# Start-up schedule of the front stage: GpSimd clear order, projection waits on TensorE, and filler matmuls around the modulation transposes

A Trainium2 kernel in raw Bass, reviewed for correctness before it was run.

## The reference

~~~python
import jax, jax.numpy as jnp
from jax import lax
import numpy as np
D_MODEL = 1024
BATCH = 1
SEQ = 128
DEPTH = 1
DEC_BATCH = 1
DEC_SEQ = 1024
PAST_LEN = 128
GRID_W = 64
H_A = 8
DK_A = 128
DV_A = 128
D_QK = H_A * DK_A
D_VA = H_A * DV_A
CHUNK = 64
CONV_K = 4
CONV_PAD_L = 2
D_B = 1024
NB_B = 8
BW_B = D_B // NB_B
LRU_C = 8.0
EPS = 1e-6
OFF_QKV = 2 * D_QK + D_VA
OFF_ZA = OFF_QKV + D_VA
OFF_XB = OFF_ZA + D_B
OFF_ZB = OFF_XB + D_B
IN_COLS = OFF_ZB + 4 * H_A
kernel_name = 'hybrid_gdn_rglru_prefix_diffusion_step'
def rmsnorm(x, w):
    xf = x.astype(jnp.float32)
    y = xf * lax.rsqrt(jnp.mean(xf * xf, axis=-1, keepdims=True) + EPS)
    return (y * w.astype(jnp.float32)).astype(x.dtype)
def l2norm(x):
    xf = x.astype(jnp.float32)
    return xf * lax.rsqrt(jnp.sum(xf * xf, axis=-1, keepdims=True) + EPS)
def dwconv_centred(x, w, b):
    n = x.shape[1]
    xp = jnp.pad(x, ((0, 0), (CONV_PAD_L, CONV_K - 1 - CONV_PAD_L), (0, 0)))
    y = xp[:, 0:n] * w[0]
    for i in range(1, CONV_K):
        y = y + xp[:, i:i + n] * w[i]
    return y + b
def delta_rule_chunked(q, k, v, g, beta, s0):
    b, h, n, dk = q.shape
    dv = v.shape[-1]
    nc = n // CHUNK
    f32 = jnp.float32
    q = (q.astype(f32) * (dk ** -0.5)).reshape(b, h, nc, CHUNK, dk)
    k = k.astype(f32).reshape(b, h, nc, CHUNK, dk)
    v = v.astype(f32).reshape(b, h, nc, CHUNK, dv)
    g = jnp.cumsum(g.astype(f32).reshape(b, h, nc, CHUNK), axis=-1)
    beta = beta.astype(f32).reshape(b, h, nc, CHUNK, 1)
    idx = jnp.arange(CHUNK)
    incl = idx[:, None] >= idx[None, :]
    strict = idx[:, None] > idx[None, :]
    decay = jnp.exp(jnp.where(incl, g[..., :, None] - g[..., None, :], -jnp.inf))
    kb = k * beta
    a_mat = jnp.where(strict, jnp.einsum('bhnik,bhnjk->bhnij', kb, k) * decay, 0.0)
    lower = a_mat + jnp.eye(CHUNK, dtype=f32)
    rhs = jnp.concatenate([v * beta, kb * jnp.exp(g)[..., None]], axis=-1)
    sol = lax.linalg.triangular_solve(lower, rhs, left_side=True, lower=True, unit_diagonal=True)
    u, w = sol[..., :dv], sol[..., dv:]
    qk = jnp.einsum('bhnik,bhnjk->bhnij', q, k) * decay
    qg = q * jnp.exp(g)[..., None]
    g_last = g[..., -1]
    kd = k * jnp.exp(g_last[..., None] - g)[..., None]
    decay_last = jnp.exp(g_last)
    def step(s, xs):
        w_c, u_c, qg_c, qk_c, kd_c, dl_c = xs
        v_new = u_c - jnp.einsum('bhck,bhkv->bhcv', w_c, s)
        o_c = jnp.einsum('bhck,bhkv->bhcv', qg_c, s) + jnp.einsum('bhcj,bhjv->bhcv', qk_c, v_new)
        s = s * dl_c[..., None, None] + jnp.einsum('bhck,bhcv->bhkv', kd_c, v_new)
        return s, o_c
    xs = tuple(jnp.moveaxis(t, 2, 0) for t in (w, u, qg, qk, kd, decay_last))
    s_fin, o = lax.scan(step, s0.astype(f32), xs)
    o = jnp.moveaxis(o, 0, 2).reshape(b, h, n, dv)
    return o, s_fin
def gdn_branch(qkv, z, gate_cols, p, s_f, s_b):
    bsz, n, _ = qkv.shape
    qkv = jax.nn.silu(dwconv_centred(qkv, p['conv_a_w'], p['conv_a_b']))
    q, k, v = jnp.split(qkv, [D_QK, 2 * D_QK], axis=-1)
    heads = lambda t, d: t.reshape(bsz, n, H_A, d).transpose(0, 2, 1, 3)
    q = l2norm(heads(q, DK_A))
    k = l2norm(heads(k, DK_A))
    v = heads(v, DV_A)
    alpha_f, beta_f, alpha_b, beta_b = jnp.split(gate_cols.astype(jnp.float32), 4, axis=-1)
    def gates(a, bt, a_log, dt_bias):
        g = -jnp.exp(a_log.astype(jnp.float32)) * jax.nn.softplus(a + dt_bias.astype(jnp.float32))
        return g.transpose(0, 2, 1), jax.nn.sigmoid(bt).transpose(0, 2, 1)
    g_f, bet_f = gates(alpha_f, beta_f, p['a_log_fwd'], p['dt_bias_fwd'])
    g_b, bet_b = gates(alpha_b, beta_b, p['a_log_bwd'], p['dt_bias_bwd'])
    o_f, sf_new = delta_rule_chunked(q, k, v, g_f, bet_f, s_f)
    flip = lambda t: jnp.flip(t, axis=2)
    o_b, sb_new = delta_rule_chunked(flip(q), flip(k), flip(v), flip(g_b), flip(bet_b), s_b)
    o = rmsnorm(o_f + flip(o_b), p['onorm_a_w'])
    o = o.transpose(0, 2, 1, 3).reshape(bsz, n, D_VA).astype(z.dtype)
    return o * jax.nn.silu(z), sf_new, sb_new
def blockdiag(x, w, b):
    bsz, n, _ = x.shape
    y = jnp.einsum('bnhi,hij->bnhj', x.reshape(bsz, n, NB_B, BW_B), w).reshape(bsz, n, D_B)
    return y + b
def rglru(x, wa, ba, wx, bx, lam, h0):
    f32 = jnp.float32
    xf = x.astype(f32)
    r = jax.nn.sigmoid(blockdiag(xf, wa.astype(f32), ba.astype(f32)))
    ig = jax.nn.sigmoid(blockdiag(xf, wx.astype(f32), bx.astype(f32)))
    log_a = -LRU_C * r * jax.nn.softplus(-lam.astype(f32))
    a = jnp.exp(log_a)
    bx_t = jnp.sqrt(-jnp.expm1(2.0 * log_a)) * (ig * xf)
    bx_t = bx_t.at[:, 0].add(a[:, 0] * h0.astype(f32))
    def comb(left, right):
        a_l, b_l = left
        a_r, b_r = right
        return a_l * a_r, a_r * b_l + b_r
    _, hs = lax.associative_scan(comb, (a, bx_t), axis=1)
    return hs, hs[:, -1]
def lru_branch(xb, z, p, h_f, h_b, col_major):
    bsz, n, _ = xb.shape
    if col_major:
        rows = n // GRID_W
        to_order = lambda t: t.reshape(bsz, rows, GRID_W, -1).transpose(0, 2, 1, 3).reshape(bsz, n, -1)
        from_order = lambda t: t.reshape(bsz, GRID_W, rows, -1).transpose(0, 2, 1, 3).reshape(bsz, n, -1)
    else:
        to_order = lambda t: t
        from_order = lambda t: t
    xc = dwconv_centred(to_order(xb), p['conv_b_w'], p['conv_b_b'])
    hf, hf_last = rglru(xc, p['lru_wa_fwd'], p['lru_ba_fwd'], p['lru_wx_fwd'], p['lru_bx_fwd'],
                       p['lru_lambda_fwd'], h_f)
    hb, hb_last = rglru(jnp.flip(xc, axis=1), p['lru_wa_bwd'], p['lru_ba_bwd'], p['lru_wx_bwd'],
                        p['lru_bx_bwd'], p['lru_lambda_bwd'], h_b)
    hsum = from_order(hf + jnp.flip(hb, axis=1)).astype(z.dtype)
    return hsum * jax.nn.silu(z), hf_last, hb_last
def trunk_layer(x, mod, s_af, s_ab, s_bf, s_bb, col_major, p):
    shift, scale, gate = jnp.split(mod, 3, axis=-1)
    h = rmsnorm(x, p['norm_w']) * (1 + scale) + shift
    proj = h @ p['w_in']
    qkv, z_a, x_b, z_b, gate_cols = jnp.split(proj, [OFF_QKV, OFF_ZA, OFF_XB, OFF_ZB], axis=-1)
    o_a, sfa, sba = gdn_branch(qkv, z_a, gate_cols, p, s_af, s_ab)
    o_b, sfb, sbb = lru_branch(x_b, z_b, p, s_bf, s_bb, col_major)
    pa = o_a @ p['w_proj_a']
    pb = o_b @ p['w_proj_b']
    g_a, g_b = jnp.split(jax.nn.sigmoid(h @ p['w_gate'] + p['b_gate']), 2, axis=-1)
    mixed = (g_a * pa + g_b * pb) @ p['w_out']
    return x + gate * mixed, sfa, sba, sfb, sbb
def setup_inputs(seed: int = 0) -> dict:
    key = jax.random.key(seed)
    ks = iter(jax.random.split(key, 64))
    nk = lambda: next(ks)
    nrm = lambda shape, s: jax.random.normal(nk(), shape, jnp.float32) * s
    L = DEPTH
    dt = jnp.exp(jax.random.uniform(nk(), (L, H_A), jnp.float32, np.log(1e-3), np.log(1e-1)))
    dt2 = jnp.exp(jax.random.uniform(nk(), (L, H_A), jnp.float32, np.log(1e-3), np.log(1e-1)))
    inv_sp = lambda d: d + jnp.log(-jnp.expm1(-d))
    a0 = jax.random.uniform(nk(), (L, D_B), jnp.float32, 0.9, 0.999)
    a1 = jax.random.uniform(nk(), (L, D_B), jnp.float32, 0.9, 0.999)
    logit = lambda a: jnp.log(a) - jnp.log1p(-a)
    return {
        'x_prompt': nrm((BATCH, SEQ, D_MODEL), 1.0),
        'x_sample': nrm((DEC_BATCH, DEC_SEQ, D_MODEL), 1.0),
        'state_a_fwd': nrm((DEC_BATCH, DEPTH, H_A, DK_A, DV_A), 0.5),
        'state_a_bwd': nrm((DEC_BATCH, DEPTH, H_A, DK_A, DV_A), 0.5),
        'state_b_fwd': nrm((DEC_BATCH, DEPTH, D_B), 0.5),
        'state_b_bwd': nrm((DEC_BATCH, DEPTH, D_B), 0.5),
        'c': nrm((DEC_BATCH, D_MODEL), 1.0),
        'c_ctx': nrm((D_MODEL,), 1.0),
        'norm_w': 1.0 + nrm((L, D_MODEL), 0.02),
        'w_mod': nrm((L, D_MODEL, 3 * D_MODEL), 0.5 * D_MODEL ** -0.5),
        'b_mod': nrm((L, 3 * D_MODEL), 0.01),
        'w_in': nrm((L, D_MODEL, IN_COLS), D_MODEL ** -0.5),
        'conv_a_w': nrm((L, CONV_K, OFF_QKV), CONV_K ** -0.5),
        'conv_a_b': nrm((L, OFF_QKV), 0.01),
        'a_log_fwd': jnp.log(jax.random.uniform(nk(), (L, H_A), jnp.float32, 1.0, 16.0)),
        'dt_bias_fwd': inv_sp(dt),
        'a_log_bwd': jnp.log(jax.random.uniform(nk(), (L, H_A), jnp.float32, 1.0, 16.0)),
        'dt_bias_bwd': inv_sp(dt2),
        'onorm_a_w': 1.0 + nrm((L, DV_A), 0.02),
        'conv_b_w': nrm((L, CONV_K, D_B), CONV_K ** -0.5),
        'conv_b_b': nrm((L, D_B), 0.01),
        'lru_wa_fwd': nrm((L, NB_B, BW_B, BW_B), BW_B ** -0.5),
        'lru_ba_fwd': nrm((L, D_B), 0.01),
        'lru_wx_fwd': nrm((L, NB_B, BW_B, BW_B), BW_B ** -0.5),
        'lru_bx_fwd': nrm((L, D_B), 0.01),
        'lru_lambda_fwd': logit(a0),
        'lru_wa_bwd': nrm((L, NB_B, BW_B, BW_B), BW_B ** -0.5),
        'lru_ba_bwd': nrm((L, D_B), 0.01),
        'lru_wx_bwd': nrm((L, NB_B, BW_B, BW_B), BW_B ** -0.5),
        'lru_bx_bwd': nrm((L, D_B), 0.01),
        'lru_lambda_bwd': logit(a1),
        'w_proj_a': nrm((L, D_VA, D_MODEL), D_VA ** -0.5),
        'w_proj_b': nrm((L, D_B, D_MODEL), D_B ** -0.5),
        'w_gate': nrm((L, D_MODEL, 2 * D_MODEL), D_MODEL ** -0.5),
        'b_gate': nrm((L, 2 * D_MODEL), 0.01),
        'w_out': nrm((L, D_MODEL, D_MODEL), D_MODEL ** -0.5),
        'final_norm_w': 1.0 + nrm((D_MODEL,), 0.02),
    }
def reference(x_prompt, x_sample, state_a_fwd, state_a_bwd, state_b_fwd, state_b_bwd, c, c_ctx,
              norm_w, w_mod, b_mod, w_in, conv_a_w, conv_a_b, a_log_fwd, dt_bias_fwd, a_log_bwd,
              dt_bias_bwd, onorm_a_w, conv_b_w, conv_b_b, lru_wa_fwd, lru_ba_fwd, lru_wx_fwd,
              lru_bx_fwd, lru_lambda_fwd, lru_wa_bwd, lru_ba_bwd, lru_wx_bwd, lru_bx_bwd,
              lru_lambda_bwd, w_proj_a, w_proj_b, w_gate, b_gate, w_out, final_norm_w):
    bp = x_prompt.shape[0]
    xp, xs = x_prompt, x_sample
    new_af, new_ab, new_bf, new_bb = [], [], [], []
    for l in range(DEPTH):
        p = {
            'norm_w': norm_w[l], 'w_in': w_in[l], 'conv_a_w': conv_a_w[l], 'conv_a_b': conv_a_b[l],
            'a_log_fwd': a_log_fwd[l], 'dt_bias_fwd': dt_bias_fwd[l],
            'a_log_bwd': a_log_bwd[l], 'dt_bias_bwd': dt_bias_bwd[l], 'onorm_a_w': onorm_a_w[l],
            'conv_b_w': conv_b_w[l], 'conv_b_b': conv_b_b[l],
            'lru_wa_fwd': lru_wa_fwd[l], 'lru_ba_fwd': lru_ba_fwd[l], 'lru_wx_fwd': lru_wx_fwd[l],
            'lru_bx_fwd': lru_bx_fwd[l], 'lru_lambda_fwd': lru_lambda_fwd[l],
            'lru_wa_bwd': lru_wa_bwd[l], 'lru_ba_bwd': lru_ba_bwd[l], 'lru_wx_bwd': lru_wx_bwd[l],
            'lru_bx_bwd': lru_bx_bwd[l], 'lru_lambda_bwd': lru_lambda_bwd[l],
            'w_proj_a': w_proj_a[l], 'w_proj_b': w_proj_b[l], 'w_gate': w_gate[l],
            'b_gate': b_gate[l], 'w_out': w_out[l],
        }
        mod_ctx = (jax.nn.silu(c_ctx) @ w_mod[l] + b_mod[l])[None, None, :]
        mod_lat = (jax.nn.silu(c) @ w_mod[l] + b_mod[l])[:, None, :]
        za = jnp.zeros((bp, H_A, DK_A, DV_A), jnp.float32)
        zb = jnp.zeros((bp, D_B), jnp.float32)
        xp, saf, sab, sbf, sbb = trunk_layer(xp, mod_ctx, za, za, zb, zb, False, p)
        new_af.append(saf.astype(x_prompt.dtype))
        new_ab.append(sab.astype(x_prompt.dtype))
        new_bf.append(sbf.astype(x_prompt.dtype))
        new_bb.append(sbb.astype(x_prompt.dtype))
        xs, _, _, _, _ = trunk_layer(xs, mod_lat, state_a_fwd[:, l], state_a_bwd[:, l],
                                     state_b_fwd[:, l], state_b_bwd[:, l], True, p)
    y_prompt = rmsnorm(xp, final_norm_w)
    y_sample = rmsnorm(xs, final_norm_w)
    new_state_a_fwd = jnp.stack(new_af, axis=1)
    new_state_a_bwd = jnp.stack(new_ab, axis=1)
    new_state_b_fwd = jnp.stack(new_bf, axis=1)
    new_state_b_bwd = jnp.stack(new_bb, axis=1)
    return (y_prompt, y_sample, new_state_a_fwd, new_state_a_bwd, new_state_b_fwd, new_state_b_bwd)
_drawn_inputs = setup_inputs
def setup_inputs(seed=0):
    import zlib
    import numpy as np
    out = dict(_drawn_inputs(seed))
    spreads = {}
    factors = {'state_a_fwd': 3.649,
     'state_a_bwd': 3.41,
     'state_b_fwd': 8.0,
     'state_b_bwd': 8.0,
     'conv_a_b': 4.312,
     'onorm_a_w': 37.614,
     'lru_ba_fwd': 24.826,
     'lru_bx_fwd': 8.0,
     'lru_ba_bwd': 25.688,
     'lru_bx_bwd': 8.0,
     'b_gate': 22.601,
     'final_norm_w': 2.682}
    for name, (base, spread) in spreads.items():
        noise = np.random.default_rng([zlib.crc32(name.encode()), seed]).standard_normal(out[name].shape)
        drawn = base * np.exp(spread * noise) if base else spread * noise
        out[name] = __import__('jax').numpy.asarray(drawn.astype(out[name].dtype))
    for name, factor in factors.items():
        out[name] = (out[name] * factor).astype(out[name].dtype)
    return out
~~~

## The kernel before

This version passed the check below.

Parts that the change does not touch are left out, as marked.

~~~python
from contextlib import ExitStack
import concourse.bass as bass
import numpy as np
from concourse import mybir
F32 = mybir.dt.float32
F32R = mybir.dt.float32r
ALU = mybir.AluOpType
ACT = mybir.ActivationFunctionType
AX = mybir.AxisListType
P = 128
D = 1024
KT = D // P
H = 8
CTX, LAT = 128, 1024
TOK = CTX + LAT
NT = TOK // P
TG = 3
NG = NT // TG
GW = TG * P
DIRS = 2
NI = NT * DIRS
NGD = NG * DIRS
GRID_W = 64
GRID_R = LAT // GRID_W
TAPS, PAD_L = 4, 2
GAP = TAPS - 1
RAW = PAD_L + CTX + GAP + LAT + 1
CONV = RAW - GAP
LAT0 = CTX + GAP
EPS = 1e-6
LRU_C = 8.0
PA_CONV = 0
PA_NORM = 120
PB = 128
PB_LRU = PB
PB_GATE = PB + 88
PB_ONORM = PB + 104
PC = 256
NLP = 11
G_NEGCUM, G_BETA, G_EXPCUM, G_EXPREST, G_EXPALL = range(5)
GR_NEGCUM, GR_EXPCUM = range(2)
HT = H * NT
# ... lines 43 to 48 left out
M_TRIU, M_TRIL, M_STRIU, M_STRIL, M_ID, M_ONE = 0, 1, 2, 3, 4, 5
NM = M_ONE + 1
class Resident:
    def __init__(self, nc, ctx):
        sb = lambda name, shape, dt=F32: ctx.enter_context(nc.sbuf_tensor(name, shape, dt))
        self.ident = sb("ident", [P, P + 1])
        self.par = sb("par", [P, 3 * P])
        with nc.sbuf_tensor("xt", [P, KT, TOK], F32) as self.xt:
            pass
        self.hhi = sb("h_hi", [P, KT, TOK], F32R)
        self.hlo = sb("h_lo", [P, KT, TOK], F32R)
        self.gates = None
        self.rate = sb("lru_rate", [P, 2, DIRS, H])
# ... lines 62 to 64 left out
class Shared:
    def __init__(self, nc, ctx):
        sb = lambda name, shape, dt=F32: ctx.enter_context(nc.sbuf_tensor(name, shape, dt))
# ... lines 68 to 70 left out
        with nc.sbuf_tensor("o_w_hi4", [P, D], F32R) as self.hi4, nc.sbuf_tensor("o_w_lo4", [P, D], F32R) as self.lo4:
# ... lines 72 to 76 left out
        self.sems = {n: nc.alloc_semaphore("s_" + n) for n in ("w_in0", "w_in1", "gw_in", "oa_store", "st_store")}
# ... lines 78 to 83 left out
def split_product(pe, out, hi, lo, rhi, rlo, k, last, stop=True):
    pe.matmul(out, hi, rhi, start=(k == 0), stop=False)
    pe.matmul(out, hi, rlo, start=False, stop=False)
    return pe.matmul(out, lo, rhi, start=False, stop=(last and stop))
def keep_busy(pe, out, ident, n):
    for _ in range(n):
        pe.matmul(out, ident, ident, start=True, stop=True)
def evacuate_lru(act, rows, src, q):
    g = q % NG
# ... lines 93 to 103 left out
def front_stage(nc, R, A, oa, rows, decay_rows, gate_rows, W):
    with ExitStack() as ctx:
        sb = lambda name, shape, dt=F32: ctx.enter_context(nc.sbuf_tensor(name, shape, dt))
        sems = []
        def sem(name):
            sems.append(nc.alloc_semaphore(name))
            return sems[-1]
        B = 32
        Q = P // B
        BB = B * B
# ... lines 114 to 126 left out
        with nc.sbuf_tensor("wg_hi", [P, KT, 4 * H], F32R) as wghi, nc.sbuf_tensor("wg_lo", [P, KT, 4 * H], F32R) as wglo:
# ... lines 128 to 147 left out
        NL = len(wlast)
# ... lines 149 to 174 left out
        bank = [ctx.enter_context(nc.psum_tensor(f"db{i}", [P, 512], F32)) for i in range(8)]
# ... lines 176 to 182 left out
        NF = NG + 1
# ... lines 184 to 186 left out
        S = {n: sem("d_" + n) for n in (
            "w_in", "w_hi", "w_lo",  "proj_mm", "proj_out", "clear", "taps", "tap0", "silu", "sq_q", "ssq_mm", "ssq",
            "kt", "ssk", "kn", "ssk4", "nc", "root", "kk", "u", "bf", "bb", "bin", "uz", "x_set", "sol", "t1", "t2",
            "w1d", "w1p", "w2c", "w2p", "w_lod", "tz", "vt_mm", "vt", "kq_mm", "kqt", "mt", "mt_out", "it", "it_out", "eg_in",
            "qg", "gr_in", "dsel", "dexp", "st_in", "p1", "vnu", "p2", "vk", "vn", "p3", "st", "st0", "ov",
            "consts_in", "rows_in", "small_in", "rows_zero", "c_in", "c_t", "c_done", "sil_c_t", "silu_c", "ident_in", "wm0", "wm1",
            "wm2", "wm3", "x0", "x1", "x2", "x3", "wg_in", "mod_row2", "rows_t", "par_done", "mod_k", "mod_row", "mod_t", "mod", "x_sq", "x_ms", "x_rstd", "x_n", "x_t",
            "x_e", "wg_hi", "wg_lo", "h_f", "h_hi", "h_lo", "g_mm", "g_row", "g_t", "g_copy", "act_exp", "dve_w", "act_ln",
            "act_th", "gates_raw", "beta", "cum_mm", "cum_exp", "dec_t", "dec_copy", "dec_out", "gl_in0", "gl_in1", "gl_in2", "gl_mm",
            "gl_copy", "gl_bias", "gl_row", "gl_out", "o0", "osq", "osum", "ro", "kacc", "z2", "ot", "fin", "own", "tap_x", "xtaps")}
# ... lines 197 to 219 left out
        NW, NX = 4, 4
        B_SHIFT, B_SCALE = PC + 32, PC + 40
        order = lambda h, s: 3 * h + ((0, 2, 1)[s] if h == 0 else s)
        QKV = (1, 2, 0)
        PRE, PERW = 3, 4
        X1 = PRE + PERW * (H - 1) + 3
        STEPS = NT
# ... lines 227 to 231 left out
        def low_done(eng, j):
# ... lines 233 to 237 left out
            else:
                eng.wait_ge(S["w_lod"], 2 * h + c - 1)
        def proj_bank(gi):
            return bank[{NG: 1, NG + 1: 6, NG + 2: 7, 2 * NG: 0}.get(gi, 6 + gi % 2)]
        x_bank = lambda t, a: bank[6 - t % 2 * 2 + a]
        def step_tile(s, d):
# ... lines 244 to 249 left out
        def _(sp):
# ... lines 251 to 272 left out
            def mod_load(n):
                if n >= NW:
                    sp.wait_ge(S["mod_k"], n - NW + 1)
                sp.dma_start(wmod[n % NW], A["w_mod"][0, n // 2 * P:(n // 2 + 1) * P, n % 2 * D:(n % 2 + 1) * D]
                             ).then_inc(S[f"wm{n % NW}"], 16)
# ... lines 278 to 330 left out
                    gate_rows_in(range(3, KT))
                    sp.wait_ge(S["gl_mm"], KT)
                    sp.dma_start(wlast[1][0:2, :], A["b_mod"][0:1, 2 * D:3 * D].broadcast_to([2, D])
                                 ).then_inc(S["gl_bias"], 16)
                else:
                    if h:
                        store_branch(h - 1)
                    load(block_of(h, 3))
                if not last:
                    sp.wait_ge(S["kqt"], (h + 1) * NG * DIRS)
                    decay_in(h + 1)
                sp.wait_ge(S["w2c"], (h + 1) * 4)
                sp.wait_ge(S["w2p"], (h + 1) * 4)
                sp.wait_ge(S["t1"], h + 1)
                for d in range(DIRS):
                    src = decay_rows[GR_EXPCUM * DIRS + d, h * NT + 1:(h + 1) * NT, :].rearrange("t p -> (t p)")
                    sp.dma_start(qg[:, d, 1:NT, :].rearrange("p t c -> p (t c)"),
                                 src.unsqueeze(0).broadcast_to([P, LAT])).then_inc(S["eg_in"], 16)
                if not last:
                    load(block_of(h + 1, 0))
                else:
                    load(X1)
                    sp.wait_ge(S["w1d"], H * 2)
                    sp.wait_ge(S["w1p"], H * 2)
                    sp.dma_start(W.wst[:, 1], A["w_gate"][0].rearrange("(k p) n -> p k n", p=P)[:, :, 0:P]
                                 ).then_inc(W.sems["w_in0"], 16)
                    sp.wait_ge(S["kqt"], H * NG * DIRS)
                    gate_weights_in(sp, A, W, 0)
                    sp.wait_ge(S["gl_row"], 2)
                    sp.dma_start(gate_rows, wlast[0][0:2, :]).then_inc(S["gl_out"], 16)
                sp.wait_ge(S["st0"], (h + 1) * DIRS)
                for d, name in enumerate(("new_af", "new_ab")):
                    sp.dma_start(A[name][0, 0, h], state0[:, d, :]).then_inc(S["st_store"], 16)
            low_done(sp, X1)
            sp.dma_start(W.wst[:, 0], w_in[:, :, 5 * D + P:5 * D + 2 * P]).then_inc(W.sems["w_in1"], 16)
            store_branch(H - 1)
            sp.wait_ge(S["gl_out"], 16)
        @block.gpsimd
        def _(pool):
            pool.memset(rows_in_, 0.0).then_inc(S["rows_zero"], 1)
            pool.memset(half[:, 0, :], -0.5).then_inc(S["clear"], 1)
            pool.memset(half[:, 1, :], 0.5).then_inc(S["clear"], 1)
            pool.wait_ge(S["clear"], 2)
            for t in range(NT):
                pool.wait_ge(S["x_sq"], t + 1)
                pool.tensor_scalar(ms[:, t:t + 1], ss[:, t:t + 1], 1.0 / D, EPS, ALU.mult, ALU.add).then_inc(S["x_ms"], 1)
                pool.wait_ge(S["x_ms"], t + 1)
                pool.tensor_tensor(rstd[:, t:t + 1], ms[:, t:t + 1], half[:, 0, t:t + 1], ALU.pow
                                   ).then_inc(S["x_rstd"], 1)
            for padded in row:
                pool.memset(padded[:, 0:PAD_L], 0.0)
                pool.memset(padded[:, PAD_L + CTX:PAD_L + CTX + GAP], 0.0)
                pool.memset(padded[:, RAW - 1:RAW], 0.0).then_inc(S["clear"], 1)
            def low(j):
                pool.wait_ge(S["w_hi"], j + 1)
                pool.tensor_tensor(wlo[:, j % 2], wst[:, :, :], whi[:, j % 2].bitcast(F32),
                                   ALU.subtract).then_inc(S["w_lo"], 1)
            def select_decays(h):
                for d in range(DIRS):
                    ds_ = slice(d * NT, (d + 1) * NT)
                    pool.wait_ge(S["gr_in"], (h + 1) * DIRS * 16)
                    pool.affine_select(out=dt[:, ds_, :], in_=dt[:, ds_, :], compare_op=ALU.is_ge, fill=1e30, base=0,
                                       pattern=[[0, NT], [1 - 2 * d, P]], channel_multiplier=2 * d - 1
                                       ).then_inc(S["dsel"], 1)
            def set_identity(h):
                if h:
                    pool.wait_ge(S["ov"], h * STEPS * DIRS)
                else:
                    pool.wait_ge(S["cum_mm"], 3)
                    pool.wait_ge(S["beta"], 1)
                pool.memset(xmat, 0.0).then_inc(S["x_set"], 1)
                pool.wait_ge(S["x_set"], 2 * h + 1)
                pool.memset(xmat[:, 0:BB:B + 1], 1.0).then_inc(S["x_set"], 1)
            def clear_tail(h):
                pool.memset(temp[:, 0:BB].rearrange("p (b n) -> p b n", n=B)[:, :, NI:B], 0.0).then_inc(S["tz"], 1)
            low(0)
            low(1)
            low(2)
            pool.wait_ge(S["x_t"], NT)
            pool.wait_ge(S["wg_lo"], 1)
            pool.memset(w1[:, :, :], 0.0).then_inc(S["clear"], 1)
            pool.memset(w2[:, :, :], 0.0).then_inc(S["clear"], 1)
            pool.wait_ge(S["mod_k"], 2 * KT)
            clear_tail(0)
            low(3)
            select_decays(0)
            for h in range(H):
                last = h == H - 1
                set_identity(h)
                pool.wait_ge(S["ssk4"], h + 1)
                pool.tensor_tensor(root[:, :], ssk4[:, :], half[:, 1, :], ALU.pow).then_inc(S["root"], 1)
                pool.wait_ge(S["root"], 2 * h + 1)
                pool.tensor_scalar(root[:, :], root[:, :], -1.0, None, ALU.mult).then_inc(S["root"], 1)
                if h:
                    pool.wait_ge(S["osum"], h)
                    pool.tensor_tensor(ro[:, :], osum[:, :], half[:, 0, :], ALU.pow).then_inc(S["ro"], 1)
                low(block_of(h, 1))
                pool.wait_ge(S["bf"], (h + 1) * Q)
                pool.wait_ge(S["bb"], (h + 1) * Q)
                low_done(pool, block_of(h, 1))
                pool.wait_ge(S["ro"], h)
                for b in range(Q):
                    bs = slice(b * B, (b + 1) * B)
                    pool.memset(umat[bs, :, bs], 0.0).then_inc(S["uz"], 1)
                pool.wait_ge(S["uz"], (h + 1) * Q)
                pool.wait_ge(S["t2"], h + 1)
                def second_blocks(dst, src_, sem, half, ns):
                    for b in range(2, Q):
                        bs = slice(b * B, (b + 1) * B)
                        pool.tensor_copy(dst[bs, ns, bs], src_[bs, :].rearrange("p (b n) -> p n b", n=B)[:, ns, :]
                                         ).then_inc(S[sem], 1)
                    pool.wait_ge(S[sem], half)
                second_blocks(w2, amat, "w2p", 4 * h + 2, slice(0, NT))
                pool.wait_ge(S["t1"], h + 1)
                second_blocks(w1, temp, "w1p", 2 * h + 2, slice(0, NI))
                second_blocks(w2, amat, "w2p", 4 * h + 4, slice(NT, NI))
                if not last:
                    select_decays(h + 1)
                    pool.wait_ge(S["w1d"], (h + 1) * 2)
                    clear_tail(h + 1)
                    low(block_of(h + 1, 0))
                else:
                    low(X1)
            pool.wait_ge(S["osum"], H)
            pool.tensor_tensor(ro[:, :], osum[:, :], half[:, 0, :], ALU.pow).then_inc(S["ro"], 1)
        @block.scalar
        def _(act):
            def high(j):
                act.wait_ge(S["w_in"], 16 * j + 16)
                if j >= 2:
                    act.wait_ge(S["proj_mm"], (j - 1) * NG)
                act.activation(whi[:, j % 2], wst[:, :, :], ACT.Copy).then_inc(S["w_hi"], 1)
            def evac(j, g, dst):
                gi = j * NG + g
                act.wait_ge(S["proj_mm"], gi + 1)
                for at, lo, hi in spans(g):
                    ins = act.activation(dst[:, at:at + hi - lo], proj_bank(gi)[:, lo:hi], ACT.Copy)
                ins.then_inc(S["proj_out"], 1)
            def evac_lru(j, g, q):
                gi = j * NG + g
                act.wait_ge(S["proj_mm"], gi + 1)
                evacuate_lru(act, rows, bank[6 + gi % 2], q).then_inc(S["proj_out"], 1)
            def next_key(h, g):
                if g == 0:
                    act.wait_ge(S["taps"], order(h, 1) + 1)
                if h == H - 1:
                    evac_lru(block_of(h, 0), g, g)
                else:
                    evac(block_of(h, 0), g, row_of(h, 0))
            def next_value(h, g):
                if g == 0:
                    act.wait_ge(S["taps"], 3 * h + 3)
                if h == H - 1:
                    evac_lru(block_of(h, 1), g, NG + g)
                else:
                    evac(block_of(h, 1), g, row_of(h, 1))
            def next_query(h, g):
                if h == H - 1:
                    return
                if g == 0:
                    act.wait_ge(S["fin"], h * NF)
                evac(block_of(h, 2), g, row_of(h, 2))
# ... lines 493 to 499 left out
            def first_tap(h, s):
                dst, c, src = (k2[:, h % 2, :], v2[:, :], q2[:, :])[s], QKV[s], row_of(h - 1, s)
                par = lambda a: R.par[:, PA_CONV + (a * 3 + c) * H + h:PA_CONV + (a * 3 + c) * H + h + 1]
                act.wait_ge(S["proj_out"], (block_of(h - 1, s) + 1) * NG)
                if s == 0 and h >= 2:
                    act.wait_ge(S["ov"], (h - 1) * STEPS * DIRS)
# ... lines 506 to 535 left out
            def z_silu(h):
                act.wait_ge(S["proj_out"], (block_of(h, 3) + 1) * NG)
                z = row_of(h, 3)[:, PAD_L:PAD_L + CONV]
                act.activation(z, z, ACT.Silu).then_inc(S["z2"], 1)
            act.dma_start(R.ident[:, :], A["consts"][:, M_ID * P:(M_ID + 1) * P + 1]).then_inc(S["ident_in"], 16)
            act.wait_ge(S["c_done"], 1)
            act.activation(sct[:, :], craw[:, :, :].rearrange("p a k -> p (a k)"), ACT.Tanh, scale=0.5
# ... lines 543 to 559 left out
            high(1)
            act.wait_ge(S["mod_k"], 2 * KT)
            for i in (2, 3):
                act.activation(modrow[:, i * 512:(i + 1) * 512], bank[i][0:2, :], ACT.Copy).then_inc(S["mod_row2"], 1)
# ... lines 564 to 571 left out
            for g in range(NG):
                act.wait_ge(S["proj_mm"], g + 1)
                for at, lo, hi in spans(g):
                    ins = act.activation(row_of(-1, 0)[:, at:at + hi - lo], bank[2 + g][:, lo:hi], ACT.Copy)
                ins.then_inc(S["proj_out"], 1)
            high(2)
            evac(1, 0, row_of(-1, 2))
# ... lines 579 to 672 left out
                                       ).then_inc(S["mt_out"], 1)
                first_blocks(slice(0, NT))
                rows_out(0)
                first_blocks(slice(NT, NI))
                rows_out(1)
                next_query(h, 2)
                def back_out(level, d):
                    width = level * B
                    dst = (w1, w2)[d]
                    prow = (3 - level) * B if d == 0 else (level - 1) * B
                    irow = prow if d == 0 else level * B
                    col = (4 - level) * B if d == 0 else 0
                    parts = ((0, NT),) if level == 1 else ((0, 5), (5, NT))
                    for p, (t0, t1) in enumerate(parts):
                        act.wait_ge(S["it"], h * 10 + (0, 2, 6)[level - 1] + d * len(parts) + p + 1)
                        act.activation(dst[irow:irow + B, d * NT + t0:d * NT + t1, col:col + width],
                                       back_bank(level, d, p)[prow:prow + B, 0:(t1 - t0) * width].rearrange(
                                           "p (t c) -> p t c", c=width), ACT.Copy).then_inc(S["it_out"], 1)
                back_out(1, 0)
                back_out(1, 1)
                if not last:
                    silu(h + 1, 0)
                back_out(2, 0)
                back_out(2, 1)
                z_out(h, 0)
                back_out(3, 0)
                back_out(3, 1)
                high(X1 if last else block_of(h + 1, 0))
                for s in range(STEPS):
                    for d in range(DIRS):
                        t = step_tile(s, d)
                        if s < STEPS - 1:
                            act.wait_ge(S["vk"], (h * (STEPS - 1) + s) * DIRS + d + 1)
                        else:
                            act.wait_ge(S["p2"], (h * STEPS + s) * DIRS + d + 1)
                        if s or h:
                            act.wait_ge(S["ov"], (h * STEPS + s - 1) * DIRS + d + 1)
                        act.activation(vn[:, d, :], bank[3 + 2 * d][:, 0:P], ACT.Copy, scale=ncol[:, d, t:t + 1]
                                       ).then_inc(S["vn"], 1)
                    if s == 0:
                        for d in range(DIRS):
                            act.wait_ge(S["p3"], h * (STEPS - 1) * DIRS + d + 1)
                            if h:
                                act.wait_ge(S["st_store"], h * 16 * DIRS)
                            act.activation(state0[:, d, :], bank[2 + 2 * d][:, P:2 * P], ACT.Copy).then_inc(S["st0"], 1)
                        act.wait_ge(S["ov"], (h * STEPS + 1) * DIRS)
                        act.activation(kacc[:, 0, :], bank[0][:, 0:P], ACT.Copy).then_inc(S["o0"], 1)
                    if not last:
                        if s == 0:
                            first_tap(h + 1, 2)
                        elif s == 1:
                            silu(h + 1, 1)
                        elif s == 4:
                            silu(h + 1, 2)
                        elif s == 5:
                            square_q(h + 1)
                        for n in range(*((0, 0), (0, 2), (2, 7), (7, 13), (13, NI))[max(s - 4, 0)]):
                            decays(h + 1, n)
                    if s == STEPS // 2:
                        z_out(h, 1)
                    elif s == STEPS - 1:
                        z_out(h, 2)
            branch_sums(H - 1)
            z_silu(H - 1)
            branch_scale(H - 1)
            act.wait_ge(S["xtaps"], 1)
            for g in range(2):
                evac_lru(X1, g, g)
        @block.tensor
        def _(pe):
            ident = R.ident[:, 0:P]
            ones = R.ident[:, P:P + 1]
            def project(j, g, ks=range(KT)):
                gi = j * NG + g
                if ks[0] == 0:
                    if g == 0:
                        low_done(pe, j)
                    if gi > NG:
                        pe.wait_ge(S["proj_out"], gi - 1 if gi > NG + 2 else NG)
                ts = slice(g * GW, (g + 1) * GW)
                for k in ks:
                    mm = split_product(pe, proj_bank(gi)[:, 0:GW], whi[:, j % 2, k, :], wlo[:, j % 2, k, :],
                                       R.hhi[:, k, ts], R.hlo[:, k, ts], k, k == KT - 1)
                if ks[-1] == KT - 1:
                    mm.then_inc(S["proj_mm"], 1)
            def turned(out, src, g):
                for t in range(TG * g, TG * (g + 1)):
                    mm = pe.transpose(out[:, t % TG * P:(t % TG + 1) * P], src(t), ident)
                return mm
            def branch_turned(h, g, out):
                if g == 0:
                    pe.wait_ge(S["kacc"], (h + 1) * NT)
                turned(out, lambda t: kacc[:, t, :], g).then_inc(S["ot"], 1)
            pe.wait_ge(S["ident_in"], 16)
            pe.wait_ge(S["c_in"], 32)
            pe.transpose(bank[4][:, 0:2 * KT], crow, R.ident[0:2 * KT, 0:2 * KT]).then_inc(S["c_t"], 1)
            keep_busy(pe, bank[7][:, 0:P], ident, 9)
            pe.wait_ge(S["silu_c"], 1)
            for t in range(KT):
                for n in range(2 * t, 2 * t + 2):
                    pe.wait_ge(S[f"wm{n % NW}"], 16 * (n // NW + 1))
                    for m in range(2):
                        mm = pe.matmul(bank[n % 2 * 2 + m][0:2, :], sc[:, :, t], wmod[n % NW][:, m * 512:(m + 1) * 512],
                                       start=(t == 0), stop=(t == KT - 1))
                    mm.then_inc(S["mod_k"], 1)
                if t == 6:
                    pe.wait_ge(S["rows_in"], 16 * len(sources))
                    pe.wait_ge(S["x_e"], NT - 1)
                    pe.wait_ge(S["c_done"], 1)
                    for j in range(3):
                        mm = pe.transpose(bank[4][:, j * P:(j + 1) * P], rows_in_[:, j, :], ident)
                    mm.then_inc(S["rows_t"], 1)
                for n in range(2 * t, min(2 * t + 2, NT)):
                    if n >= 2:
                        pe.wait_ge(S["x_e"], n - 1)
                    pe.wait_ge(S["x_n"], n + 1)
                    for k in range(KT):
                        mm = pe.transpose(x_bank(n, k // 4)[:, (k % 4) * P:(k % 4 + 1) * P],
                                          xn[n % 2][:, k * P:(k + 1) * P], ident)
                    mm.then_inc(S["x_t"], 1)
            for i in range(2 * KT):
                if i % 4 == 0:
                    pe.wait_ge(S["mod_row" if i < KT else "mod_row2"], i % KT // 4 + 1)
                mm = pe.transpose(bank[5][:, 2 * i:2 * i + 2], modrow[:, i * P:(i + 1) * P], R.ident[0:2, 0:2])
            mm.then_inc(S["mod_t"], 1)
            keep_busy(pe, bank[0][:, 0:P], ident, 5)
            pe.wait_ge(S["x_e"], NT)
            pe.wait_ge(S["mod"], 2)
            pe.wait_ge(S["par_done"], 1)
            low_done(pe, 0)
            pe.wait_ge(S["wg_lo"], 1)
            for k in range(KT):
                pe.wait_ge(S["h_hi"], k + 1)
                for g in range(NG):
                    ts = slice(g * GW, (g + 1) * GW)
                    pe.matmul(bank[2 + g][:, 0:GW], whi[:, 0, k, :], R.hhi[:, k, ts], start=(k == 0), stop=False)
                    pe.matmul(bank[2 + g][:, 0:GW], wlo[:, 0, k, :], R.hhi[:, k, ts], start=False, stop=False)
                pe.wait_ge(S["h_lo"], k + 1)
                for g in range(NG):
                    ts = slice(g * GW, (g + 1) * GW)
                    mm = pe.matmul(bank[2 + g][:, 0:GW], whi[:, 0, k, :], R.hlo[:, k, ts], start=False, stop=(k == KT - 1))
                    if k == KT - 1:
                        mm.then_inc(S["proj_mm"], 1)
                for g in range(NG):
                    ts = slice(g * GW, (g + 1) * GW)
                    mm = split_product(pe, bank[5 + g][0:4 * H, 0:GW], wghi[:, k, :], wglo[:, k, :], R.hhi[:, k, ts],
                                       R.hlo[:, k, ts], k, k == KT - 1)
            mm.then_inc(S["g_mm"], 1)
            project(1, 0)
            pe.wait_ge(S["g_row"], NG)
            for t in range(NT):
                mm = pe.transpose(bank[0][:, t * 4 * H:(t + 1) * 4 * H], gfeat[:, t * P:(t + 1) * P],
                                  R.ident[0:4 * H, 0:4 * H])
            mm.then_inc(S["g_t"], 1)
            project(1, 1)
            project(1, 2)
            pe.wait_ge(S["g_copy"], 1)
            project(2, 0, range(0, 4))
            pe.wait_ge(S["consts_in"], 16 * len(consts))
            pe.wait_ge(S["gates_raw"], 3)
            pe.wait_ge(S["proj_out"], NG)
            tri_at = lambda m: tri[:, m * P:(m + 1) * P]
            sums = ((tri_at(M_TRIU), tri_at(M_TRIL)), (tri_at(M_STRIL), tri_at(M_STRIU)), (ones_, ones_))
            for n, pair in enumerate(sums):
                for d in range(DIRS):
                    mm = pe.matmul(bank[2 + n][:, d * HT:(d + 1) * HT], pair[d],
                                   gam[:, d].rearrange("p h t -> p (h t)"), start=True, stop=True)
                mm.then_inc(S["cum_mm"], 1)
            project(2, 0, range(4, KT))
            pe.wait_ge(S["cum_exp"], 2)
            pe.wait_ge(S["proj_out"], NG + 1)
            for a, kind in enumerate((G_NEGCUM, G_EXPCUM)):
                for d in range(DIRS):
                    mm = pe.transpose(bank[1][0:HT, (2 * a + d) * P:(2 * a + d + 1) * P],
                                      R.gates[:, kind, d].rearrange("p h t -> p (h t)"), ident)
            mm.then_inc(S["dec_t"], 1)
            project(2, 1)
            project(2, 2)
            pe.wait_ge(S["cum_exp"], 4)
            for h in range(H):
                last = h == H - 1
                key = lambda t: k2[:, h % 2, tile_at(t):tile_at(t) + P]
                query = lambda t: q2[:, tile_at(t):tile_at(t) + P]
                value = lambda t: v2[:, tile_at(t):tile_at(t) + P]
                pe.wait_ge(S["sq_q"], h + 1)
                for t in range(NT):
                    mm = pe.matmul(bank[5][:, t:t + 1], cb_[:, tile_at(t):tile_at(t) + P], ones, start=True, stop=True)
                mm.then_inc(S["ssq_mm"], 1)
                for g in range(NG):
                    turned(bank[2 + g], key, g).then_inc(S["kt"], 1)
                def gram(g, at):
                    for t in range(TG * g, TG * (g + 1)):
                        mm = pe.matmul(at[:, t % TG * P:(t % TG + 1) * P], key(t), key(t), start=True, stop=True)
                    mm.then_inc(S["kk"], 1)
                if h == 0:
                    project(block_of(h, 0), 0)
                pe.wait_ge(S["ssq"], h + 1)
                gram(0, bank[5])
                project(block_of(h, 0), 0 if h else 1)
                pe.wait_ge(S["kn"], h * NG + 1)
                gram(1, bank[2])
                pe.wait_ge(S["kn"], h * NG + 2)
                gram(2, bank[3])
# ... lines 876 to 900 left out
                else:
                    pe.wait_ge(S["proj_out"], block_of(h, 3) * NG)
                    for k in range(KT):
                        pe.wait_ge(S[f"gl_in{k % NL}"], 16 * (k // NL + 1))
# ... lines 905 to 1017 left out
        def _(dve):
# ... lines 1019 to 1023 left out
            def conv(h, s, taps):
# ... lines 1025 to 1027 left out
                for a in taps:
                    if a == 1 and h:
                        dve.wait_ge(S["tap0"], 3 * (h - 1) + s + 1)
                    if a == 0:
                        dve.wait_ge(S["proj_out"], (j + 1) * NG)
                        ins = dve.tensor_scalar(dst, src[:, 0:CONV], par(0), par(4), ALU.mult, ALU.add)
                    else:
# ... lines 1035 to 1040 left out
            def lru_tap(a):
                par = lambda at: R.par[:, PB_LRU + at * H:PB_LRU + at * H + 1]
                if a == 0:
                    dve.wait_ge(S["proj_out"], (block_of(H - 1, 0) + 1) * NG)
                    dve.wait_ge(S["kqt"], H * NG * DIRS)
                    ins = dve.tensor_scalar(W.xc, rows[:, 0, 0:CONV], par(0), par(4), ALU.mult, ALU.add)
# ... lines 1047 to 1055 left out
            def branch_out(h, g):
                dve.wait_ge(S["z2"], h + 1)
                dve.wait_ge(S["ot"], h * NG + g + 1)
                for at, lo, hi in spans(g):
                    dve.scalar_tensor_tensor(out=cc[:, g * GW + lo:g * GW + hi], in0=bank[(3, 0, 1)[g]][:, lo:hi],
                                             scalar=R.par[:, PB_ONORM:PB_ONORM + 1], in1=row_of(h, 3)[:, at:at + hi - lo],
                                             op0=ALU.mult, op1=ALU.mult).then_inc(S["fin"], 1)
            def low(j):
                dve.wait_ge(S["w_hi"], j + 1)
                dve.tensor_tensor(wlo[:, j % 2], wst[:, :, :], whi[:, j % 2].bitcast(F32),
# ... lines 1066 to 1088 left out
            dve.tensor_tensor(wglo[:, :, :], wg, wghi[:, :, :].bitcast(F32), ALU.subtract).then_inc(S["wg_lo"], 1)
            dve.wait_ge(S["mod_k"], 2 * KT)
            for i in range(2):
                dve.tensor_copy(modrow[:, i * 512:(i + 1) * 512], bank[i][0:2, :]).then_inc(S["mod_row"], 1)
# ... lines 1093 to 1102 left out
            def low_rows(k):
                dve.wait_ge(S["h_hi"], k + 1)
                dve.tensor_tensor(R.hlo[:, k, :], hf[:, k % 2, :], R.hhi[:, k, :].bitcast(F32), ALU.subtract
                                  ).then_inc(S["h_lo"], 1)
            for k in range(KT):
                if k >= 2:
                    dve.wait_ge(S["h_lo"], k - 1)
                for a, ts in ((0, slice(0, CTX)), (1, slice(CTX, TOK))):
                    ins = dve.tensor_scalar(hf[:, k % 2, ts], xt[:, k, ts], gain[:, a, k:k + 1], shift[:, a, k:k + 1],
# ... lines 1112 to 1168 left out
            for h in range(H):
# ... lines 1170 to 1222 left out
                for k in range(B - 1):
                    solve(k)
                    if not last and k == 12:
                        low(block_of(h, 2))
                    elif h and k in (13, 14, 15):
                        branch_out(h - 1, k - 13)
                    elif k == 26:
                        low(block_of(h, 3))
                dve.transpose(out=amat.rearrange("p (c n) -> p c n", n=B),
                              in_=xmat.rearrange("p (i c) -> p c i", c=B)).then_inc(S["t2"], 1)
# ... lines 1233 to 1295 left out
def tail_stage(nc, R, A, oa, ob, gb, gate_rows, rows, W):
    with ExitStack() as ctx:
        sb = lambda name, shape, dt=F32: ctx.enter_context(nc.sbuf_tensor(name, shape, dt))
        sems = []
        def sem(name):
            sems.append(nc.alloc_semaphore(name))
# ... lines 1302 to 1304 left out
        with nc.sbuf_tensor("l_tg", [P, 4, CONV], F32) as tg:
# ... lines 1306 to 1309 left out
        with ExitStack() as early:
            eb = lambda name, shape, dt=F32R: early.enter_context(nc.sbuf_tensor(name, shape, dt))
# ... lines 1312 to 1316 left out
        with ExitStack() as early:
            eb = lambda name, shape: early.enter_context(nc.sbuf_tensor(name, shape, F32))
# ... lines 1319 to 1323 left out
        NMORE = KT - 4
# ... lines 1325 to 1333 left out
        bank = [ctx.enter_context(nc.psum_tensor(f"mb{i}", [P, 512], F32)) for i in range(8)]
        raw, zraw = rows[:, 0, :], rows[:, 1, 0:TOK]
        NO = 3
# ... lines 1337 to 1341 left out
        HALF = D // 2
        GN = 386
        groups = tuple((min(g * GN, CONV - CONV % 2 + 1 - 384) if g == NG - 1 else g * GN, 384 if g == NG - 1 else GN)
                       for g in range(NG))
        NGATE = 4 * NG
        S = {n: sem("t_" + n) for n in (
# ... lines 1348 to 1370 left out
        FIRST_A = len(blocks)
        FIRST_B = FIRST_A + KT
        blocks += [("a", k) for k in range(KT)] + [("b", k) for k in range(KT)]
        NB = len(blocks)
# ... lines 1375 to 1684 left out
        def _(pe):
# ... lines 1686 to 1725 left out
            for p in range(FIRST_A, NB):
                if p == FIRST_A + 2:
# ... lines 1728 to 1730 left out
                    pe.transpose(b[0:DIRS * H, 0:P], R.newb[:, :, :].rearrange("p d h -> p (d h)"),
                                 R.ident[:, 0:P]).then_inc(S["nb_t"], 1)
                    used[b.name] = ("nb", 1)
                project(p)
# ... lines 1735 to 1901 left out
def build(nc, A):
    oa = nc.dram_tensor("branch_a", (D, TOK), F32, kind="Internal").ap()
    ob = nc.dram_tensor("branch_b", (D, TOK), F32, kind="Internal").ap()
    gb = nc.dram_tensor("merge_gates_b", (D, TOK), F32, kind="Internal").ap()
    decay_rows = nc.dram_tensor("decay_rows", (2 * DIRS, HT, P), F32, kind="Internal").ap()
    gate_rows = nc.dram_tensor("gate_rows", (2, D), F32, kind="Internal").ap()
    with ExitStack() as ctx:
        R = Resident(nc, ctx)
        rows = ctx.enter_context(nc.sbuf_tensor("padded_rows", [P, 2, RAW], F32))
        W = Shared(nc, ctx)
        front_stage(nc, R, A, oa, rows, decay_rows, gate_rows, W)
        tail_stage(nc, R, A, oa, ob, gb, gate_rows, rows, W)
_INS = ["x_prompt", "x_sample", "state_a_fwd", "state_a_bwd", "state_b_fwd", "state_b_bwd", "c", "c_ctx", "norm_w",
# ... lines 1915 to 1918 left out
_OUTS = [("y_prompt", (1, CTX, D)), ("y_sample", (1, LAT, D)), ("new_af", (1, 1, H, P, P)), ("new_ab", (1, 1, H, P, P)),
         ("new_bf", (1, 1, D)), ("new_bb", (1, 1, D))]
def kernel(**inputs):
# ... lines 1922 to 1925 left out
    for name in _INS:
        a = np.ascontiguousarray(inputs[name])
        arrays[f"in_{name}"] = a
        args[name] = nc.dram_tensor(f"in_{name}", a.shape, mybir.dt.from_np(a.dtype), kind="ExternalInput").ap()
    arrays["in_consts"] = constants()
    args["consts"] = nc.dram_tensor("in_consts", (P, NM * P), F32, kind="ExternalInput").ap()
    for name, shape in _OUTS:
        args[name] = nc.dram_tensor(f"out_{name}", shape, F32, kind="ExternalOutput").ap()
# ... lines 1934 to 1937 left out
~~~

## The change

The change tightens the start of the front stage. GpSimd clears `w1` and `w2` while the normalised rows are still being made, instead of after the third weight split. Projection groups 4 to 6 stop waiting for evacuations whose banks they do not reuse. Extra throw-away identity matmuls keep TensorE active while it waits for the modulation rows and the first normalised rows.

~~~diff
--- before.py
+++ after.py
@@ -404,15 +404,16 @@
             def clear_tail(h):
                 pool.memset(temp[:, 0:BB].rearrange("p (b n) -> p b n", n=B)[:, :, NI:B], 0.0).then_inc(S["tz"], 1)
             low(0)
             low(1)
-            low(2)
             pool.wait_ge(S["x_t"], NT)
             pool.wait_ge(S["wg_lo"], 1)
+            pool.wait_ge(S["mod_k"], 2 * KT)
+            pool.wait_ge(S["h_lo"], 3)
             pool.memset(w1[:, :, :], 0.0).then_inc(S["clear"], 1)
             pool.memset(w2[:, :, :], 0.0).then_inc(S["clear"], 1)
-            pool.wait_ge(S["mod_k"], 2 * KT)
             clear_tail(0)
+            low(2)
             low(3)
             select_decays(0)
             for h in range(H):
                 last = h == H - 1
@@ -746,10 +747,10 @@
                 gi = j * NG + g
                 if ks[0] == 0:
                     if g == 0:
                         low_done(pe, j)
-                    if gi > NG:
-                        pe.wait_ge(S["proj_out"], gi - 1 if gi > NG + 2 else NG)
+                    if gi > 2 * NG:
+                        pe.wait_ge(S["proj_out"], gi - 1)
                 ts = slice(g * GW, (g + 1) * GW)
                 for k in ks:
                     mm = split_product(pe, proj_bank(gi)[:, 0:GW], whi[:, j % 2, k, :], wlo[:, j % 2, k, :],
                                        R.hhi[:, k, ts], R.hlo[:, k, ts], k, k == KT - 1)
@@ -789,14 +790,15 @@
                     for k in range(KT):
                         mm = pe.transpose(x_bank(n, k // 4)[:, (k % 4) * P:(k % 4 + 1) * P],
                                           xn[n % 2][:, k * P:(k + 1) * P], ident)
                     mm.then_inc(S["x_t"], 1)
+            keep_busy(pe, bank[4][:, 3 * P:4 * P], ident, 4)
             for i in range(2 * KT):
                 if i % 4 == 0:
                     pe.wait_ge(S["mod_row" if i < KT else "mod_row2"], i % KT // 4 + 1)
                 mm = pe.transpose(bank[5][:, 2 * i:2 * i + 2], modrow[:, i * P:(i + 1) * P], R.ident[0:2, 0:2])
             mm.then_inc(S["mod_t"], 1)
-            keep_busy(pe, bank[0][:, 0:P], ident, 5)
+            keep_busy(pe, bank[0][:, 0:P], ident, 12)
             pe.wait_ge(S["x_e"], NT)
             pe.wait_ge(S["mod"], 2)
             pe.wait_ge(S["par_done"], 1)
             low_done(pe, 0)
~~~

## The check

The check is the build for the chip, then a run in the instruction-level simulator with its race detector on. The run must end, and the outputs must be finite and agree with the reference within bounds. The ways it can end:

A. it passes
B. a data race: two accesses to the same memory (SBUF, PSUM or DRAM) that nothing orders, a PSUM bank conflict among them
C. a semaphore race: a wait that different increments can meet, or an increment or clear that is not ordered with a wait and can change what the wait sees
D. deadlock or hang: instructions wait on each other for ever, whether the build finds the cycle, the simulator stops, or the run times out
E. NaN or inf turns up in an output or on the way
F. wrong values: finite, but they differ from the reference by more than the check allows
G. a read of memory that was never written or still holds another tile's data, or an access out of bounds
H. the build refuses the kernel: no space, an operand or instruction that the hardware rules do not allow, or a check of the builder such as low-precision accumulation
I. the chip stops the program with an error

## The review, before the run

**Filler matmuls in bank 4 (least trusted).** The new line is `keep_busy(pe, bank[4][:, 3 * P:4 * P], ident, 4)`. It comes right after the modulation loop.

At `t == 6` the same loop transposes the parameter rows into `bank[4][:, j * P:(j + 1) * P]` for j = 0..2 and signals `rows_t`. Another engine then copies columns 0..383 to `R.par` and signals `par_done`. TensorE first waits with `pe.wait_ge(S["par_done"], 1)` well after the new filler.

Between `rows_t` and the filler, TensorE waits only on `wm2` and `wm3`. Those are weight loads gated by TensorE's own `mod_k`, so no visible edge runs from the parameter copy to the filler.

The columns are disjoint: 384..511 against 0..383. The bank and all four quadrants are the same. The Trainium skill, "PSUM — Partial Sum Buffer", says a TensorE write and another engine's read of one bank and quadrant collide even at different columns.

The other fillers avoid this. Bank 7 is used while the `c_t` result sits in bank 4. Bank 0 is used only after `mod_row` reached 2.

The one escape is a copy placed after a wait on `mod_t`, since TensorE finishes the filler before those transposes. The copy's line is not shown. Signalling rows at `t == 6` suggests an early copy.

The filler's `start=True` clears written-bits in bank 4 but not data. No accumulation is open there, so values survive.

**Projection waits.** Before, gi = 4 and 5 waited for `proj_out` 3, and gi = 6 waited for 5. Now the first wait is at gi = 7.
- gi = 4 and 5 use banks 6 and 7. These last held gate features, and `pe.wait_ge(S["g_row"], NG)` precedes both.
- gi = 6 uses bank 0, which held the gate transposes. `pe.wait_ge(S["g_copy"], 1)` precedes it.
- gi = 7 returns to bank 7 (gi = 5) and waits for 6. gi = 8 returns to bank 6 and waits for 7. Safe.
- The cumulative sums overwrite banks 2 to 4 after their own `pe.wait_ge(S["proj_out"], NG)`. The decay transposes reuse bank 1 after `NG + 1`. Both waits remain.
- `whi[:, 0]` for j = 2 is replaced only after `proj_mm` 3, and `low_done(pe, 2)` still guards its use.

**GpSimd order.** `low(2)` waits for `w_hi` 3, so it used to place the clears after `proj_mm` 3. Now the clears need `x_t` 9, `wg_lo` 1, `mod_k` 16 and `h_lo` 3.

`h_lo` 3 implies that the modulation transposes and everything earlier on VectorE are done. `hf` is live until `h_lo` 8. It has 2 × 1152 elements, the same size as `w1`, so an overlay would race. The allocations are hidden. However, the old explicit `x_t` and `wg_lo` waits were already implied by `low(2)`. They read like the complete list for `w1` and `w2` from an earlier order.

**Deadlock.** `h_lo` 3 needs ScalarE past `high(1)`, the modulation rows and VectorE. GpSimd's part of that is its first three memsets, `low(0)` and the `rstd` loop, all issued earlier. No cycle.

**Counts.** `clear`, `tz` and `w_lo` keep their totals. `w_lo` still rises in order for j = 0..3, and `w_lo` 3 follows `w_hi` 3, so `wlo[:, 0]` is free by then.

**Longer bank 0 filler.** Twelve matmuls instead of five, after `mod_row` reached 2 and before the gate transposes. TensorE is the only user in that window. Safe.

**Numerics, shapes and space.** No result expression changes. The filler output is 128 × 128 in one bank, and no allocation is added.

The doubt that remains is the unordered sharing of bank 4. Disjoint columns save it only if the detector compares bytes rather than banks.

Chances: A 0.37, B 0.52, C 0.02, D 0.03, E 0.01, F 0.02, G 0.01, H 0.01, I 0.01.

Forecast: B.

## The result

The version failed with a data race.

~~~text
PsumBankConflict: PSUM bank conflict (core 0): DVE READ(db4) and the earlier PE WRITE(db4) both use PSUM bank 4, partitions 0-31, and nothing orders them: the earlier instruction is PE instruction #121 and engine DVE is only synchronized with PE instructions through #113. Two engines may not access one 2048-byte PSUM bank within the same 32-partition quadrant at the same time, reads included and whether or not their bytes overlap (here partitions 0-127 on PE and 0-127 on DVE): the bank is one single-ported RAM per partition and the hardware does not arbitrate. On trn2 the NEFF runs to completion and NRT reports TRAINIUM_NC_ERROR_TYPE_PSUM_COLLISION (NRT_EXEC_COMPLETED_WITH_ERR, code 1004), a colliding read can return corrupted data and a colliding Activation or DVE write is mostly dropped; measured for every pairing of a PE write, an Activation read or write and a DVE read or write in one block, clean across quadrants and across banks. Order the two with a semaphore wait, or put them on different banks. (neuron-cc's scheduler fences such pairs, in a pass concourse does not run; Tile serializes the accesses to each PSUM bank.)
Prior Instruction I-3103 :  PE Matmult out=[dt.float32@db4_set+384:[[512, 128], [1, 128]]] in=[dt.float32@ident_set:[[129, 128], [1, 128]], dt.float32@ident_set:[[129, 128], [1, 128]]] start_tensor_calc=True stop_tensor_calc=True tile_size=(128, 128) tile_position=(0, 0) 
Current Instruction I-8553 : DVE TensorCopy wait:S[d_rows_t]>=1 out=[dt.float32@par_set:[[384, 128], [1, 384]]] in=[dt.float32@db4_set:[[512, 128], [1, 384]]]  update:S[d_par_done]++1
~~~

## The repair

A later version passed the same check. Against the failing version:

~~~diff
--- before.py
+++ after.py
@@ -785,18 +785,19 @@
                     mm.then_inc(S["rows_t"], 1)
                 for n in range(2 * t, min(2 * t + 2, NT)):
                     if n >= 2:
                         pe.wait_ge(S["x_e"], n - 1)
                     pe.wait_ge(S["x_n"], n + 1)
                     for k in range(KT):
                         mm = pe.transpose(x_bank(n, k // 4)[:, (k % 4) * P:(k % 4 + 1) * P],
                                           xn[n % 2][:, k * P:(k + 1) * P], ident)
                     mm.then_inc(S["x_t"], 1)
+            pe.wait_ge(S["par_done"], 1)
             keep_busy(pe, bank[4][:, 3 * P:4 * P], ident, 4)
             for i in range(2 * KT):
                 if i % 4 == 0:
                     pe.wait_ge(S["mod_row" if i < KT else "mod_row2"], i % KT // 4 + 1)
                 mm = pe.transpose(bank[5][:, 2 * i:2 * i + 2], modrow[:, i * P:(i + 1) * P], R.ident[0:2, 0:2])
             mm.then_inc(S["mod_t"], 1)
             keep_busy(pe, bank[0][:, 0:P], ident, 12)
             pe.wait_ge(S["x_e"], NT)
             pe.wait_ge(S["mod"], 2)
~~~

## Why

**The fault.** The added line `keep_busy(pe, bank[4][:, 3 * P:4 * P], ident, 4)` writes PSUM bank 4 while VectorE may still have to read it. Inside the modulation loop, at `t == 6`, TensorE transposes the parameter rows into `bank[4][:, j * P:(j + 1) * P]` for j = 0..2, columns 0 to 383, and the last transpose raises `rows_t`. VectorE copies those columns to `par`. The tool prints that copy with `wait:S[d_rows_t]>=1` and `update:S[d_par_done]++1`.

**What TensorE does meanwhile.** At `t == 7` it waits on `wm2` and `wm3`, and runs four matmuls into banks 0 to 3. No normalised tile is left to transpose, because `range(2 * t, min(2 * t + 2, NT))` is empty from `t == 5` on. Then it starts the filler. The first TensorE wait on `par_done` stands further down, after the modulation transposes and the bank 0 filler. So no edge leads from the copy to the filler.

**The instruction numbers agree.** TensorE's matrix instructions, counted in code order:
- 1 transpose for `c_t` and 9 fillers in bank 7: 10.
- 4 matmuls in each of `t` = 0..6: 28, making 38.
- 8 transposes for each of the nine x tiles: 72, making 110.
- 3 transposes of the parameter rows: 113.
- 4 matmuls at `t == 7`: 117.
- 4 fillers in bank 4: 121.

The copy's wait on `rows_t` therefore covers TensorE through #113, as the message says, and #121 is the last of the four new fillers. Since `mod_k` reaches 16 at #117, the copy also comes before VectorE's wait `dve.wait_ge(S["mod_k"], 2 * KT)`.

The columns do not overlap: the filler starts at `db4_set+384` and the copy reads 384 columns from 0. That does not help. Both span partitions 0-127 of one bank, and the rule goes by bank and quadrant.

**The repair.** It adds one line, `pe.wait_ge(S["par_done"], 1)`, just before the filler. The copy itself increments `par_done`, so its read is complete before any filler writes bank 4. This is a real ordering edge and cures the race. The copy waits on `rows_t`, raised earlier in TensorE's stream, and the repaired version ran to its end, so the new wait made no deadlock. The later `par_done` wait remains and is now already met when reached.

Everything else in the change is untouched by the repair: the earlier clears of `w1` and `w2`, the moved `low(2)`, the looser wait in `project`, and the bank 0 filler of 12. The repaired version passed the check with all of these in place, so none of them caused the failure.

**Not settled.** The evidence does not show how late the copy ran behind the filler, nor what VectorE was doing before it. It also does not show how much of the filler's time the new wait costs. Putting the filler in another free bank might avoid the wait, but that was not run.

## On a chip

Yes, it can do harm: if the filler and the copy overlap in time, the run can end with status 1004 and the copy into `R.par` can receive corrupted parameters. This rests on the tool message and on the Trainium skill, "PSUM — Partial Sum Buffer", which reports collisions even at disjoint columns of one bank and quadrant. Whether the two would overlap in a given run on a chip was not measured.

## The review in hindsight

The review named the cause and the letter. The deciding step was "Between `rows_t` and the filler, TensorE waits only on `wm2` and `wm3`". It listed every TensorE wait between the producer of bank 4's contents and the new write, and none came from VectorE. It also noted that TensorE first waits on `par_done` well after the new filler, and the repair adds that same wait earlier.

One closing doubt was not needed: "Disjoint columns save it only if the detector compares bytes rather than banks". The review had already cited the rule that the bank and quadrant decide, whatever the columns, so this gave little support to the 0.37 for a pass. The other open suspicion, that `w1` might overlay the live `hf`, was fairly left open. The repaired version kept the earlier clears and passed.

## What to carry to other kernels

A throw-away matmul is still a PSUM write. Before adding a filler, find the last read or write of its bank on every other engine, and the TensorE wait that proves that access is done; then check that the next access by another engine waits for the filler. Unused columns of a bank are not free while another engine reads the rest, because accesses conflict by bank and 32-partition quadrant. If the wait that proves it stands later in TensorE's stream, add it ahead of the filler, after checking that what it waits for does not depend on TensorE work that comes after that point.
